# A change to a kernel

A Trainium2 kernel in raw Bass. Each change is traced through the code before it is run; then its result is given, and at the end why.

## The inputs

From the reference program:

~~~python
D_MODEL = 1024
BATCH = 1
SEQ = 1024
DEPTH = 1
DEC_BATCH = 8
DEC_SEQ = 1
PAST_LEN = 1024
PAGE_SIZE = 128
N_ADA = 6
EPS = 1e-6
NEG_INF = -1e30
ROPE_THETA = 500000.0
MLA_HEADS = 8
Q_LORA = 256
KV_LORA = 128
QK_NOPE = 64
QK_ROPE = 32
QK_DIM = QK_NOPE + QK_ROPE
V_HEAD = 64
LAT_DIM = KV_LORA + QK_ROPE
Q_BLOCK = 128
DIL_GROUPS = ((128, 1), (512, 4), (2048, 16))
N_DIL_GROUPS = 3
DIL_HEADS = 4
DIL_HEAD_DIM = 128
ROT_DIM = DIL_HEAD_DIM // 4
PEER_HEADS = 8
N_KEYS = 128
N_EXPERTS = N_KEYS * N_KEYS
PK_DIM = 256
PK_HALF = PK_DIM // 2
PEER_TOPK = 16
PEER_BLOCK = 256
O_KVL = Q_LORA
O_KR = O_KVL + KV_LORA
O_DIL = O_KR + QK_ROPE
O_GATE = O_DIL + 3 * N_DIL_GROUPS * DIL_HEADS * DIL_HEAD_DIM
IN_COLS = O_GATE + 2 * D_MODEL
MLA_OUT = MLA_HEADS * V_HEAD
DIL_OUT = DIL_HEADS * DIL_HEAD_DIM
kernel_name = 'hybrid_mla_dilated_peer_step'
~~~

The reference program's inputs, by name, type and shape:

~~~text
x_prompt: float32 [1, 1024, 1024]
x_sample: float32 [8, 1, 1024]
c_prompt: float32 [1, 1024]
c_sample: float32 [8, 1024]
cache_latent: float32 [1, 80, 128, 160]
state_dil0: float32 [1, 8, 128, 2, 4, 128]
state_dil1: float32 [1, 8, 512, 2, 4, 128]
state_dil2: float32 [1, 8, 1024, 2, 4, 128]
page_table: int32 [8, 8]
norm_mix_g: float32 [1, 1024]
norm_ffn_g: float32 [1, 1024]
w_ada: float32 [1, 1024, 6144]
b_ada: float32 [1, 6144]
w_in: float32 [1, 1024, 7072]
g_q_lora: float32 [1, 256]
g_kv_lora: float32 [1, 128]
w_uq: float32 [1, 256, 8, 96]
w_uk: float32 [1, 128, 8, 64]
w_uv: float32 [1, 128, 8, 64]
g_mla_qn: float32 [1, 96]
g_mla_kn: float32 [1, 96]
g_dil_qn: float32 [1, 128]
g_dil_kn: float32 [1, 128]
w_branch_mla: float32 [1, 512, 1024]
w_branch_dil: float32 [1, 512, 1024]
w_out: float32 [1, 1024, 1024]
w_pq: float32 [1, 1024, 2048]
sub_keys: float32 [1, 8, 2, 128, 128]
expert_u: float32 [1, 16384, 1024]
expert_v: float32 [1, 16384, 1024]
~~~

## The kernel

This version passes the check below. Parts that the changes do not touch are left out, as marked.

~~~python
from contextlib import ExitStack
import concourse.bass as bass
import math
import numpy as np
from concourse import mybir
F32 = mybir.dt.float32
F32R = mybir.dt.float32r
I32 = mybir.dt.int32
U32 = mybir.dt.uint32
BF16 = mybir.dt.bfloat16
ACT = mybir.ActivationFunctionType
ALU = mybir.AluOpType
AX = mybir.AxisListType
P = 128
D = 1024
KD = D // P
NPR = 1024
NSA = 8
# ... lines 19 to 22 left out
TILES = [(t * P, P) for t in range(NPR // P)] + [(NPR, NSA)]
EPS = 1e-6
NEG = -1e30
# ... lines 26 to 31 left out
NG, DH, DE = 3, 4, 128
GW = DH * DE
RH = 16
PAGE, NPAGE, PAST = 128, 8, 1024
PH, NK, TOPK = 8, 128, 16
EARLY, MIX_BATCHES = 2, 30
# ... lines 38 to 43 left out
class Steps:
# ... lines 45 to 52 left out
    def loop(self, i, per, first=0):
        self.base, self.per = self.n, per
        self.off = (i - first) * per if first else i * per
# ... lines 56 to 70 left out
def sub_slice(g, b, row0=0):
    first, step = sub_tokens(g, b)
    return slice(first - row0, first - row0 + step * (P - 1) + 1, step)
# ... lines 74 to 83 left out
def setup(nc, c, ctx, IN, OUT):
    def sem(name):
        return ctx.enter_context(nc.semaphore(name))
    def sb(name, shape, dt=F32):
        return ctx.enter_context(nc.sbuf_tensor(name, shape, dt))
    c.nc, c.IN, c.OUT = nc, IN, OUT
    c.psum = ctx.enter_context(nc.psum_tensor("banks", [P, 8, 512], F32))
    c.ps = [c.psum[:, i] for i in range(8)]
    c.vstep = Steps(sem("vector_step"))
# ... lines 93 to 98 left out
    c.dram = {}
    def scratch(name, shape):
        c.dram[name] = nc.dram_tensor(name, shape, F32, kind="Internal").ap()
    scratch("x1_dram", (P, KD, TOK))
    scratch("q_dil_sample", (NG, NSA * GW))
# ... lines 104 to 109 stand in the diff
    return [ctx.enter_context(c.nc.sbuf_tensor(name, shape, F32, side="right")) for name, shape in tensors.items()]
def same_place(c, ctx, shape, tensors, **side):
    found = []
    for name, dt in tensors[:-1]:
        with c.nc.sbuf_tensor(name, shape, dt, **side) as t:
            found.append(t)
    return found + [ctx.enter_context(c.nc.sbuf_tensor(tensors[-1][0], shape, tensors[-1][1], **side))]
# ... lines 117 to 128 left out
def add_bias(dve, c, first, products):
    tiles = slice(first * KD, (first + 2) * KD)
# ... lines 131 to 137 left out
def stage_ada_and_norm(c):
# ... lines 139 to 141 left out
    with ExitStack() as ctx:
# ... lines 143 to 145 left out
        sc, bT = c.silu_c, c.b_adaT
# ... lines 147 to 160 left out
        with nc.Block() as block:
# ... lines 162 to 200 left out
            def _(dve):
# ... lines 202 to 204 left out
                dve.tensor_tensor(sc[:], sig[:], cT[:], ALU.mult).then_inc(silu, 1)
# ... lines 206 to 227 left out
            def _(pe):
# ... lines 229 to 236 left out
                for n in range(NOW):
                    pe.wait_ge(w_in[n % SL], 16 * (n // SL + 1))
                    for k in range(KD):
                        ins = pe.matmul(out[:, n * (1 + NSA):(n + 1) * (1 + NSA)], w[n % SL][:, k, :],
                                        sc[:, k, :], start=(k == 0), stop=(k == KD - 1))
# ... lines 242 to 268 left out
def stage_mla_project(c):
    nc, IN, OUT = c.nc, c.IN, c.OUT
    HB = MH // 2
    NT = len(TILES)
    with ExitStack() as ctx:
# ... lines 274 to 292 left out
        A, B, KV, TR, KN, V, X0, X1 = c.ps
# ... lines 294 to 301 left out
        with nc.Block() as block:
            @block.sync
            def _(sp):
# ... lines 305 to 308 left out
                for i in range(4):
                    sp.wait_ge(lat_out[i], 16 * ((NT + 3 - i) // 4))
# ... lines 311 to 465 left out
            def _(dve):
# ... lines 467 to 516 left out
                dve.wait_ge(s["lat"], NT)
                dve.tensor_copy(c.lat_s[:], lat[(NT - 1) % 4][0:NSA, :])
def stage_attention(c, name, heads, width, QT, KT, V, span, finish, normed):
    nc = c.nc
    NT = NPR // P
# ... lines 522 to 530 left out
    with ExitStack() as ctx:
# ... lines 532 to 536 left out
        s = {t: c.sem(f"{name}_{t}") for t in "mm nmax exp turn copy pv out tile".split()}
        S = [c.ps[0:2], c.ps[2:4]]
# ... lines 539 to 560 left out
        with nc.Block() as block:
# ... lines 562 to 622 left out
            def _(dve):
                def maxima(u):
# ... lines 625 to 630 left out
                    at = (m0 % 4) * P
# ... lines 632 to 710 left out
def stage_mla_sample(c):
    nc, IN = c.nc, c.IN
    R = MH * NSA
# ... lines 714 to 716 left out
    M = P // 4
    with ExitStack() as ctx:
# ... lines 719 to 734 left out
        sc = sb("scores", [R, PAST + NSA])
# ... lines 736 to 741 left out
        s = {t: c.sem("ms_" + t) for t in ("prep qw kr tr trc kn sq red sc root inv invt invc new nmax "
                                           "exp norm pt ptc ctx ctxr ctxt ctxc out zero").split()}
        pages_in = [c.sem(f"ms_pages{b}") for b in range(NSA)]
        S = c.ps[6:8]
        with nc.Block() as block:
# ... lines 747 to 760 left out
            def _(pe):
# ... lines 762 to 781 left out
                for q in range(NQ):
# ... lines 783 to 795 left out
                    pe.matmul(S[half][0:R, :], qrz[:, b * R:(b + 1) * R], krT[q % 2][:, :],
                              start=False, stop=(b == NSA - 1)).then_inc(s["sc"], 1)
# ... lines 798 to 809 left out
                pe.transpose(c.ps[5][0:NSA, 0:R], sc[:, PAST:PAST + NSA], c.ident[0:R, 0:R]).then_inc(s["pt"], 1)
# ... lines 811 to 833 left out
            def _(act):
                def copies(q):
                    act.wait_ge(s["tr"], q + 1)
                    if q >= 2:
                        act.wait_ge(s["sc"], q - 1)
# ... lines 839 to 857 left out
                act.activation(sc[:], sc[:], ACT.Exp, bias=st[:, 0:1], accum_out=st[:, 1:2]).then_inc(s["exp"], 1)
# ... lines 859 to 867 left out
            def _(dve):
# ... lines 869 to 909 left out
                for i in range(2):
                    dve.wait_ge(s["sc"], 2 * NSA)
# ... lines 912 to 915 left out
                dve.tensor_reduce(st[:, 0:1], sc[:], AX.X, ALU.max, negate=True).then_inc(s["nmax"], 1)
                dve.wait_ge(s["exp"], 1)
                c.vstep(dve, dve.reciprocal(st[:, 2:3], st[:, 1:2]))
                dve.tensor_scalar(sc[:], sc[:], st[:, 2:3], None, ALU.mult).then_inc(s["norm"], 1)
# ... lines 920 to 1091 left out
class StoreOutput(Finish):
# ... lines 1093 to 1129 left out
    def sync(self, sp, o, s):
        for b in range(NPR // P):
            sp.wait_ge(s["out"], DH * (b + 1))
            sp.dma_start(self.c.dram["o_group"][self.g][sub_slice(self.g, b)], o[b % 2][:]).then_inc(self.used, 16)
        sp.wait_ge(self.used, self.per_tile * (NPR // P))
class StoreAndScore(StoreOutput):
# ... lines 1136 to 1163 left out
    def sync(self, sp, o, s):
        self.load(sp, 0)
        self.load(sp, 1)
        for b in range(NPR // P):
            sp.wait_ge(s["out"], DH * (b + 1))
            sp.dma_start(self.c.dram["o_group"][self.g][sub_slice(self.g, b)], o[b % 2][:]).then_inc(self.used, 16)
# ... lines 1170 to 1173 left out
class LastKeys:
# ... lines 1175 to 1177 left out
    def load_last(self, sp, room):
        g, n, step = NG - 1, P // 2, GROUPS[NG - 1][1]
        for i, landed in enumerate(self.landed):
            state = self.c.IN[f"state{g}"][2 * i:2 * i + 2, 0:step * (n - 1) + 1:step, 0:GW]
            for k in range(2):
                at = slice(k * n, (k + 1) * n)
                q = self.c.dram["q_dil_sample"][g, (2 * i + k) * GW:(2 * i + k + 1) * GW]
                sp.dma_start(room[at, 2 * i], state[k]).then_inc(landed, 16)
                sp.dma_start(room[at, 2 * i + 1], q.unsqueeze(0).to_broadcast([n, GW])).then_inc(landed, 16)
    def score_last(self, dve, i, room):
# ... lines 1188 to 1191 left out
        for k in range(2):
            at = slice(k * n, (k + 1) * n)
            ins = dve.tensor_reduce(c.scoresT[at, g, :, 2 * i + k], q[at].rearrange("p (h e) -> p h e", e=DE), AX.X, ALU.add)
        c.vstep(dve, ins)
class Combine(Finish):
    per_tile = 1
    turn_at = 3
    R, M, NT = DH * NSA, P // 4, NPR // P
# ... lines 1200 to 1207 left out
    def space(self, room, ctx):
        c, NT, R = self.c, self.NT, self.R
        at = 0
        flat = self.w[1][:].rearrange("p k n -> p (k n)")
        def take(*shape):
            nonlocal at
            n, at = math.prod(shape), at + math.prod(shape)
# ... lines 1215 to 1228 left out
        self.sc = sb("scores", [R, NG, P + NSA])
# ... lines 1230 to 1278 left out
    def after_output(self, dve, u, o, att):
# ... lines 1280 to 1308 left out
        if u == 13:
            dve.wait_ge(s["s_exp"], 1)
            c.vstep(dve, dve.reciprocal(self.st[0:R, 2:3], self.st[0:R, 1:2]))
            dve.tensor_scalar(self.sc[:], self.sc[:], self.st[0:R, 2:3], None, ALU.mult).then_inc(s["norm"], 1)
# ... lines 1313 to 1315 left out
    def mix(self, dve, b, o, att):
        c, s, x, e = self.c, self.s, self.x[b % 2], self.e[b % 2]
        dve.wait_ge(s["first"], b + 1)
# ... lines 1319 to 1332 left out
    def scaled(self, act, b):
# ... lines 1334 to 1339 left out
        ins.then_inc(s["first"], 1)
# ... lines 1341 to 1432 left out
def stage_mix(c):
    nc, IN = c.nc, c.IN
    KO, HP, G, NE = GW // P, 2 * PH, 2, EARLY * P
# ... lines 1436 to 1444 left out
    with ExitStack() as ctx:
# ... lines 1446 to 1457 left out
        sc, sc2 = (ring[:, 0, at:at + NE].rearrange("p (n e) -> p n e", e=NK) for at in (2 * NE, 3 * NE))
# ... lines 1459 to 1480 left out
        Q, S = c.ps[6], c.ps[7]
# ... lines 1482 to 1507 left out
        with nc.Block() as block:
            @block.sync
            def _(sp):
# ... lines 1511 to 1530 left out
                def keep(p):
                    for m in range(KD):
                        sp.wait_ge(s["out"], m + 1 if p == 0 else O1 + 2 * (m + 1))
                        sp.dma_start(c.dram["x1_dram"][:, m, own(p)], x[:, m, own(p)]).then_inc(s["stored"], 16)
# ... lines 1535 to 1571 left out
            def _(pool):
                pool.wait_ge(s["half_tile"], 1)
                for b in range(NB):
                    for j in range(G):
# ... lines 1576 to 1578 left out
                        at = c.expert0[:, b * G + j:b * G + j + 1]
# ... lines 1580 to 1583 left out
            def _(pe):
# ... lines 1585 to 1610 left out
                def projected(v):
# ... lines 1612 to 1615 left out
                    first = p * O1
# ... lines 1617 to 1635 left out
                def scores(n):
                    pe.wait_ge(s["q_copy"], n + 1)
                    if n:
                        pe.wait_ge(s["sc_copy"], n)
# ... lines 1640 to 1649 left out
                for u in range(S1, len(SUBS)):
                    gated(u)
                    if u == S1 + ROUTER_AT:
# ... lines 1653 to 1659 left out
                        for half, bank in enumerate((S, Q)):
                            pe.wait_ge(s["sc_copy"], HP)
# ... lines 1662 to 1669 left out
            def _(act):
# ... lines 1671 to 1703 left out
                def copied_scores(n):
# ... lines 1705 to 1707 left out
                    act.activation(sc, S[:, 0:NE].rearrange("p (t k) -> p t k", k=NK), ACT.Copy).then_inc(s["sc_copy"], 1)
# ... lines 1709 to 1760 left out
            def _(dve):
# ... lines 1762 to 1816 left out
                def picks(part):
                    if part < 4:
                        (pk.best_pairs if part % 2 == 0 else pk.indices)(dve, 0, part // 2)
                    if part == 1:
                        pk.experts(dve, 0, c.expert0, 0, PH // 2).then_inc(s["half_tile"], 1)
# ... lines 1822 to 1864 left out
                for z in range(len(SUBS) - S1):
# ... lines 1866 to 1869 left out
                    if z == ROUTER_AT:
                        for hp in range(HP):
                            dve.wait_ge(s["sc_copy"], hp + 1)
                            for part in range(4):
                                top16(part, hp)
                                dve.wait_ge(s["top"], hp * 4 + part + 1)
# ... lines 1876 to 1898 left out
class Picks:
    def __init__(self, c, ctx, order, name, expert, gate, space, axes=None):
# ... lines 1901 to 1905 left out
        self.best = sb("best", [P, PH, TOPK])
        self.besti = sb("besti", [P, PH, TOPK], U32)
# ... lines 1908 to 1913 left out
        self.axes = axes if axes is not None else sb("axes", [P, 2, PH, TOPK])
        self.st = sb("stats", [P, 2, PH])
        self.expert = expert or [c.expert0, sb("expert1", [P, PH * TOPK], U32)]
        self.gate = gate or [c.gate0] + [sb(f"gate{i}", [P, PH * TOPK]) for i in (1, 2)]
# ... lines 1918 to 1920 left out
    def best_pairs(self, dve, t, half):
        c, n = self.c, TILES[t][1]
        HH = PH // 2
# ... lines 1924 to 1926 left out
        for k in range(5):
            a0, na, nb = 2 ** k - 1, 2 ** k if k < 4 else 1, TOPK >> k
            shape = [n, HH, na, nb]
            ins = dve.tensor_tensor(C[0:n, :, k * TOPK:k * TOPK + na * nb].rearrange("p h (a b) -> p h a b", b=nb),
                                    c.top_of(t)[0][0:n, hs, 0, a0:a0 + na].unsqueeze(3).to_broadcast(shape),
                                    c.top_of(t)[0][0:n, hs, 1, 0:nb].unsqueeze(2).to_broadcast(shape), ALU.add)
# ... lines 1933 to 1936 left out
        for h in range(HH):
            dve.max_index(besti[0:n, h, 0:8], best[0:n, h, 0:8], C[0:n, h])
            ins = dve.match_replace(rest[0:n, h], best[0:n, h, 0:8], C[0:n, h], NEG)
# ... lines 1940 to 1943 left out
        for h in range(HH):
            ins = dve.max_index(besti[0:n, h, 8:16], best[0:n, h, 8:16], rest[0:n, h])
        c.vstep(dve, ins)
    def indices(self, dve, t, half):
        c, n = self.c, TILES[t][1]
        HH = PH // 2
# ... lines 1950 to 1955 left out
        c.vstep(dve, dve.tensor_copy(self.topf[0:n], c.top_of(t)[1][0:n, hs]))
# ... lines 1957 to 1972 left out
    def differences(self, dve, t):
# ... lines 1974 to 1976 left out
        dve.tensor_tensor(best[0:n], best[0:n], self.st[0:n, 0].unsqueeze(2).to_broadcast([n, PH, TOPK]),
                          ALU.subtract).then_inc(self.diff, 1)
    def exps(self, act, t):
        n = TILES[t][1]
        act.wait_ge(self.diff, self.order.index(t) + 1)
        act.activation(self.best[0:n], self.best[0:n], ACT.Exp).then_inc(self.exp, 1)
    def experts(self, dve, t, expert, first, heads):
        n = TILES[t][1]
        a = self.axes[0:n, :, first:first + heads].rearrange("p j h k -> p j (h k)")
        return dve.scalar_tensor_tensor(out=expert[0:n, first * TOPK:(first + heads) * TOPK], in0=a[:, 0],
                                        scalar=float(NK), in1=a[:, 1], op0=ALU.mult, op1=ALU.add)
    def finish(self, dve, t, gate, expert=None, first=0):
        c, n, at = self.c, TILES[t][1], self.order.index(t) + 1
        dve.wait_ge(self.exp, at)
        c.vstep(dve, dve.tensor_reduce(self.st[0:n, 0], self.best[0:n], AX.X, ALU.add))
        c.vstep(dve, dve.reciprocal(self.st[0:n, 1], self.st[0:n, 0]))
        ins = dve.tensor_tensor(gate[0:n].rearrange("p (h k) -> p h k", k=TOPK), self.best[0:n],
                                self.st[0:n, 1].unsqueeze(2).to_broadcast([n, PH, TOPK]), ALU.mult)
        if expert is not None:
            c.vstep(dve, ins)
            ins = self.experts(dve, t, expert, first, PH - first)
        ins.then_inc(self.done, 1)
        dve.wait_ge(self.done, at)
def stage_ffn(c):
    nc, IN, OUT = c.nc, c.IN, c.OUT
    HP = 2 * PH
    NT = len(TILES)
    NE = EARLY * P
    CL = (TOK - NE) // 2
    LATE = list(range(EARLY, NT))
    SPARSE, DENSE = [0, 1, 2, 3, 4, NT - 1], [5, 6, 7]
    NS = len(SPARSE)
    TAIL = NS - 1
    D0, ND = TILES[DENSE[0]][0], P * len(DENSE)
    G, RB = 2, 5
    RS = G * RB
    PER = PH * TOPK // G
    TAILB = PH * TOPK * NSA // P // G
    batches = [(i, b) for i in range(NS) for b in range(0 if i else MIX_BATCHES, TAILB if i == TAIL else PER)]
    first = [batches.index((i, 0 if i else MIX_BATCHES)) for i in range(NS)] + [len(batches)]
    ORDER = [1] + DENSE + [2, 3, 4, NT - 1]
    ON_PE = 2
    BP = first[ON_PE]
    DB = 3
    LATE_PER = 3
    PICK0, HOT0, HOTS = HP * LATE_PER + 3, HP * LATE_PER + 8, 3
    HALF0 = HP // 2 * LATE_PER + 12
    QUADS = ND // 4
    BQ = GBLK // 4
    DENSE0 = BP
# ... lines 2027 to 2031 left out
    PIECES |= {PICK0 + k - 2: (DENSE[0], k) for k in range(2, 5)}
    PIECES |= {PICK0 + at + 2 * k: (t, k) for t, at in zip(DENSE[1:], (4, 14)) for k in range(5)}
    PIECES |= {PICK0 + 27 + 3 * k: (2, k) for k in range(5)}
    PIECES |= {first[i + 1] - 12 + 2 * k: (SPARSE[i + 1], k) for i in range(ON_PE, TAIL - 1) for k in range(5)}
# ... lines 2036 to 2042 stand in the diff
        n, k = divmod(B - DENSE0, 3)
        return 2 * n + k if 0 <= 2 * n + k < NK and n >= 0 and k < 2 else None
    def quads_at(B):
        return range((B - HOT0) * HOTS, (B - HOT0 + 1) * HOTS) if HOT0 <= B < HOT0 + QUADS // HOTS else ()
    FEW, FEW_AT, MANY_AT = 3, HOT0 - 2, HOT0 + (QUADS - BQ) // HOTS + 6
    place = [B % FEW if FEW_AT <= B < MANY_AT else (B - (0 if B < FEW_AT else first[TAIL])) % RB for B in range(len(batches))]
    uses = [place[0:B + 1].count(place[B]) for B in range(len(batches))]
    last = [max((n for n in range(B) if place[n] == place[B]), default=None) for B in range(len(batches))]
    TURNS = [max(dense_at(B) or 0 for B in range(DENSE0, first[n + 1] + OUT_AT + 1)) for n in range(1, TAIL - 1)]
    with ExitStack() as ctx:
        sb = lambda t, shape, dt=F32: ctx.enter_context(nc.sbuf_tensor("ff_" + t, shape, dt))
        pk = Picks(c, ctx, ORDER, "pk_", None, None, None,
                   c.spare[:, 16 * P:18 * P].rearrange("p (j h k) -> p j h k", j=2, k=TOPK))
        ring = sb("rows", [P, RS, 2 * D])
        rows = [ring[:, i] for i in range(RS)]
        h_row = [sb(f"h_row{i}", [P, D]) for i in range(2)]
        acc = [c.acc0, sb("acc1", [P, D])]
# ... lines 2060 to 2065 stand in the diff
        ts = sb("tail_y", [P, KD, NSA])
        ownerT = sb("ownerT", [P, NSA])
        pick_t = sb("pick_tail", [P, TAILB * G], U32)
        gate_t = sb("gate_tail", [P, TAILB * G])
        room = sb("room", [P, NK * GBLK])
        part = lambda at, n: room[:, at:at + n]
        w = [part(i * D, D).rearrange("p (k e) -> p k e", e=P) for i in range(2)]
        transit = [part((4 + i) * D, D) for i in range(NS - 2)]
        keys = part(2 * D, HP * NK).rearrange("p (n e) -> p n e", e=NK)
        qT = [part(4 * D + i * 2 * CL, 2 * CL) for i in range(2)]
        sc = part(4 * D + 4 * CL, len(LATE) * NK).rearrange("p (n e) -> p n e", e=NK)
        sc2 = part(5 * D + 4 * CL, len(LATE) * NK).rearrange("p (n e) -> p n e", e=NK)
        second = ring[:, FEW * G:FEW * G + 4].rearrange("p r f -> p (r f)")
        stage = [t.rearrange("p (a n) -> p a n", n=GBLK) for t in (second, part(0, NK * GBLK))]
        u = [part(i * D, D).rearrange("p (k e) -> p k e", e=P) for i in range(4)]
        v = [part((4 + i) * D, D) for i in range(4)]
        hot1 = [c.h2[:, r, 0:4 * NK].rearrange("p (q e) -> p q e", e=NK) for r in range(RQ)]
        hot2 = [c.h2[:, RQ + r, 0:4 * NK].rearrange("p (q e) -> p q e", e=NK) for r in range(RQ)]
        pick_last = c.spare[:, DB * G * P + D:DB * G * P + D + P]
        pick_places = [c.h2[:, n, 4 * P:5 * P] for n in range(KD)] + [pick_last]
        pick = lambda j, at: pick_places[3 * j + at // P][:, at % P:at % P + 1]
# ... lines 2087 to 2093 left out
        w_in = [c.sem(f"ff_w_in{i}") for i in range(2)]
        u_in, v_in = ([c.sem(f"ff_{t}_in{i}") for i in range(4)] for t in "uv")
        h_out = [c.sem(f"ff_h_out{i}") for i in range(2)]
        g_part = [c.sem(f"ff_g_part{i}") for i in range(8)]
        g_in, g_out = ([c.sem(f"ff_{t}{i}") for i in range(2)] for t in ("g_in", "g_out"))
# ... lines 2099 to 2105 stand in the diff
        Y = [c.psum[:, 2 * j:2 * j + 2] for j in range(len(DENSE))]
        SD = c.psum[:, 6]
        TT = (T, SD)
        gate2 = c.mod[:, 5]
        gates = c.dram["gates_dram"]
        half_rows = [slice(h * 512, (h + 1) * 512) for h in range(2)]
        def x1_at(n):
            return (n % 3, n // 3 + 1) if n <= TAIL else (n - TAIL + 2, 1)
        def top16(dve, part, tiles, hp):
            T = lambda t, a: c.top_of(t)[0][0:TILES[t][1], hp // 2, hp % 2, a:a + 8]
# ... lines 2116 to 2121 stand in the diff
                    dve.max_index(I(t, 0), T(t, 0), sc[0:n, i])
                    ins = dve.match_replace(sc2[0:n, i], T(t, 0), sc[0:n, i], NEG)
                elif part == 2:
                    ins = dve.max(T(t, 8), sc2[0:n, i])
# ... lines 2126 to 2131 stand in the diff
                sp.dma_start(keys, IN["keysT"]).then_inc(s["keys_in"], 16)
                sp.dma_start(ownerT[:], IN["ownerT"]).then_inc(s["small_in"], 16)
                for n in range(HP):
                    if n >= 2:
                        sp.wait_ge(s["q_mm"], n - 1)
                    sp.dma_start(w[n % 2], IN["w_pq"][n]).then_inc(w_in[n % 2], 16)
                    if n == 1:
                        for i in range(2, NS):
                            t0, m = TILES[SPARSE[i]]
                            sp.wait_ge(s["h_copy"], i)
                            sp.dma_start(c.dram["h_rows"][t0:t0 + m], transit[i - 2][0:m]).then_inc(h_out[i % 2], 16)
                KL = QUADS // BQ - 1
                for k in range(KL):
                    sp.wait_ge(s["hot_copy"], (k + 1) * BQ)
                    sp.dma_start(gates[k].rearrange("p a n -> p (a n)"), stage[k % 2].rearrange("p a n -> p (a n)"))\
                      .then_inc(g_out[k % 2], 16)
                sp.wait_ge(s["hot_copy"], QUADS)
                for i in range(8):
                    cut = slice(i * NK // 8, (i + 1) * NK // 8)
# ... lines 2151 to 2153 left out
                def load_u(e):
                    if e < 4:
                        sp.wait_ge(g_part[e], 16)
                    else:
                        sp.wait_ge(s["s_mm"], e - 3)
# ... lines 2159 to 2161 left out
                for e in range(NK):
                    if e + 2 < NK:
                        load_u(e + 2)
                    if e % 2 == 0:
                        f = e // 2
                        if f >= 2:
                            sp.wait_ge(s["d_a"], e - 2)
                        sp.wait_ge(g_part[e * 8 // NK], 16)
# ... lines 2170 to 2174 left out
                    else:
                        sp.wait_ge(s["y_mm"], e - 3)
                    sp.dma_start(v[e % 4], IN["v"][e]).then_inc(v_in[e % 4], 16)
                    if e == TAIL_OUT:
                        sp.wait_ge(pk.done, len(ORDER))
                        sp.dma_start(c.dram["tail_pick"], pk.expert[TAIL % 2][0:NSA]).then_inc(s["tail_out"], 16)
                        sp.dma_start(c.dram["tail_gate"], pk.gate[TAIL % 2][0:NSA]).then_inc(s["tail_out"], 16)
                    if e == TAIL_BACK:
                        sp.wait_ge(s["tail_out"], 32)
                        for dst, src in ((pick_t, "tail_pick"), (gate_t, "tail_gate")):
                            sp.dma_start(dst[:], c.dram[src].rearrange("t (s g) -> (t s) g", g=TAILB * G))\
                                .then_inc(s["tail_in"], 16)
            @block.gpsimd
            def _(pool):
                for B, (i, b) in enumerate(batches):
                    t0, n = TILES[SPARSE[i]]
                    if b == 0 and 1 <= i < TAIL:
                        pool.wait_ge(pk.done, ORDER.index(SPARSE[i]) + 1)
# ... lines 2193 to 2196 left out
                    if last[B] in ON_VEC:
                        pool.wait_ge(s["early"], by_vec(last[B]) * G)
                    elif last[B] is not None and last[B] < BP:
                        pool.wait_ge(s["psum"], by_pe(last[B]))
                    elif last[B] is not None:
                        pool.wait_ge(s["sum"], (last[B] - BP + 1) * G)
                    picks = pick_t if i == TAIL else pk.expert[i % 2]
                    for j in range(G):
                        r = place[B] * G + j
                        at = picks[:, b * G + j:b * G + j + 1]
                        pool.indirect_dma_start(out=rows[r][:, :], out_offset=None, in_=IN["uv"][:, :],
                                                in_offset=bass.IndirectOffsetOnAxis(ap=at, axis=0))\
                            .then_inc(rows_in[r], 16)
                    if i == TAIL:
                        continue
                    if b == 10 and 1 <= i:
# ... lines 2213 to 2215 left out
                        pool.wait_ge(s["dot"], first[i])
                        src, dst = c.dram["h_rows"][t1:t1 + m], h_row[(i + 1) % 2]
# ... lines 2218 to 2225 left out
            def _(dve):
                def picks(t, part):
                    i = SPARSE.index(t) if t in SPARSE else None
# ... lines 2229 to 2231 left out
                        pk.differences(dve, t)
                    if part == 4:
                        pk.finish(dve, t, pk.gate[2 if i is None else i % 2], None if i is None else pk.expert[i % 2])
                pk.prepare(dve)
                def early_sums(B):
# ... lines 2237 to 2243 stand in the diff
                        if n:
                            dve.wait_ge(s["early"], n)
                        if fresh and j == 0:
                            ins = dve.tensor_scalar(y[:], v, weight, None, ALU.mult)
# ... lines 2248 to 2250 left out
                        ins.then_inc(s["early"], 1)
                def sums(B):
# ... lines 2253 to 2255 left out
                    for j in range(G):
# ... lines 2257 to 2261 left out
                        else:
                            dve.wait_ge(s["sum"], (B - BP) * G + j)
# ... lines 2264 to 2266 left out
                def add_out(n, t):
# ... lines 2268 to 2272 left out
                    for half in range(2):
                        dve.wait_ge(s["turn"], 2 * n + half + 1)
                        f = slice(half * KD // 2, (half + 1) * KD // 2)
                        if t == NT - 1:
# ... lines 2277 to 2284 left out
                for B, (i, b) in enumerate(batches):
                    if B in first[0:2]:
# ... lines 2287 to 2297 left out
                    if B - 1 in ON_VEC:
                        early_sums(B - 1)
                    hp, part = divmod(B - 3, LATE_PER)
                    if 0 <= hp < HP:
                        if part == 0:
                            dve.wait_ge(s["sc_copy"], hp + 1)
# ... lines 2304 to 2309 stand in the diff
                            dve.wait_ge(s["p_copy"], min(ORDER.index(t) - 1, len(DENSE)))
                        picks(t, part)
                    if B == TURN0:
                        add_out(0, SPARSE[0])
                    for q in quads_at(B):
                        if q % (P // 4) == 0:
                            dve.wait_ge(s["p_copy"], q // (P // 4) + 1)
                        if q >= RQ:
                            dve.wait_ge(s["hot_mm"], q - RQ + 1)
                        for k in range(4):
                            at = 4 * q + k
                            ins = dve.tensor_scalar(hot1[q % RQ][:, k], c.iota[:], pick(0, at), pick(2, at),
                                                    ALU.is_equal, ALU.mult)
                        ins.then_inc(s["hot1"], 1)
                        if q % 2:
                            continue
                        at, four = 4 * q, [P, 4, NK]
                        dve.tensor_tensor(hot2[q % RQ], c.iota[:].unsqueeze(1).to_broadcast(four),
                                          pick_places[3 + at // P][:, at % P:at % P + 4].unsqueeze(2).to_broadcast(four),
                                          ALU.is_equal).then_inc(s["hot2"], 1)
                    e = dense_at(B)
                    if e is not None:
                        dve.wait_ge(g_in[e // 2 % 2], 32 * (e // 4 + 1))
                        dve.wait_ge(s["d_gelu"], e + 1)
                        if e >= 2:
                            dve.wait_ge(s["y_mm"], e - 1)
                        dve.tensor_tensor(blocks(ad[e % 2]), blocks(ge[e % 2]), g2[e // 2 % 2][:, :, :, e % 2], ALU.mult)\
                           .then_inc(s["d_a"], 1)
                    if b == OUT_AT and 2 <= i < TAIL:
                        add_out(i - 1, SPARSE[i - 1])
                    if B > BP:
# ... lines 2341 to 2344 left out
                for k, t in enumerate(DENSE):
                    add_out(NS + k, t)
            @block.scalar
            def _(act):
                def queries(n, width, chunks):
                    if n >= 2:
                        act.wait_ge(s["sc_mm"], n - 1)
                    act.wait_ge(s["q_mm"], n + 1)
                    for i in range(chunks):
                        ins = act.activation(qT[n % 2][:, i * width:(i + 1) * width], Q[:, i, 0:width], ACT.Copy)
                    ins.then_inc(s["q_copy"], 1)
# ... lines 2356 to 2361 stand in the diff
                        m = min(4, full - i)
                        ins = act.activation(sc[:, i:i + m],
                                             S[:, i // 4, 0:m * NK].rearrange("p (t k) -> p t k", k=NK), ACT.Copy)
                    if full < len(tiles):
# ... lines 2366 to 2371 stand in the diff
                    act.wait_ge(s["dot"], B + 1)
                    act.activation(act_of[:, place[B]], dots[:, place[B]], ACT.Gelu).then_inc(s["gelu"], 1)
                    act.wait_ge(s["gelu"], B + 1)
                    for j in range(G):
# ... lines 2376 to 2378 left out
                    if i < ON_PE and B not in ON_VEC:
                        n = by_pe(B) - 1
                        act.wait_ge(s["a"], B + 1)
                        if n >= DB:
                            act.wait_ge(s["psum"], n - DB + 1)
# ... lines 2384 to 2386 left out
                def load_x1(n, t):
# ... lines 2388 to 2391 left out
                    act.dma_start(x1[k][:, :, 0:m], c.dram["x1_dram"][:, :, t0:t0 + m]).then_inc(x_in[k], 16)
# ... lines 2393 to 2397 left out
                def sum_copy(i):
                    act.wait_ge(s["psum"], by_pe(first[i + 1] - 1))
                    act.activation(acc[i][:].rearrange("p (a q) -> p a q", a=2), A, ACT.Copy).then_inc(s["accc"], 1)
                for k, i in enumerate(ROWS_ORDER):
                    n = TILES[SPARSE[i]][1]
                    for half in range(2):
# ... lines 2404 to 2406 left out
                        if half == 0:
                            ins.then_inc(s["d_turn"], 1)
                    ins.then_inc(s["h_copy"], 1)
                for B, (i, b) in enumerate(batches):
                    hp, part = divmod(B, LATE_PER)
                    if hp < HP and part == LATE_PER - 1:
                        if hp == 0:
                            for k in range(2):
                                act.wait_ge(h_out[k], 16 * (NS - 2) // 2)
                        queries(hp, CL, 2)
# ... lines 2417 to 2420 left out
                        store_out(i - 1, SPARSE[i - 1])
                    if i == TAIL - 1 and b in (40, 42):
                        n = TAIL - 1 + (b - 40) // 2
                        load_x1(n, SPARSE[n])
                    if b == 0 and 1 <= i <= ON_PE:
# ... lines 2426 to 2431 stand in the diff
                        k = DENSE.index(PIECES[B - 1][0])
                        act.wait_ge(s["p_mm"], k + 1)
                        for j in range(3):
                            ins = act.activation(pick_places[3 * j + k], T[:, j * P:(j + 1) * P], ACT.Copy)
                        ins.then_inc(s["p_copy"], 1)
                    for q in quads_at(B):
                        if q % 2 == 0:
                            continue
                        if q % (P // 4) == 1:
                            act.wait_ge(s["p_copy"], q // (P // 4) + 1)
                        if q >= RQ:
                            act.wait_ge(s["hot_mm"], q - RQ + 1)
# ... lines 2444 to 2446 left out
                        act.activation(hot2[q % RQ], hot2[q % RQ], ACT.Relu, scale=-1.0, bias=1.0)\
                           .then_inc(s["hot2_act"], 1)
                    for q in quads_at(B - 1):
                        if q % BQ == 0:
                            if q == 0:
                                act.wait_ge(s["psum"], by_pe(FEW_AT - 1))
                                act.wait_ge(s["early"], len(ON_VEC) * G)
                            elif q == BQ:
                                act.wait_ge(s["top"], 4 * HP)
                            else:
                                act.wait_ge(g_out[q // BQ % 2], 16 * (q // BQ // 2))
                        act.wait_ge(s["hot_mm"], q + 1)
                        at = 4 * (q % BQ)
                        act.activation(stage[q // BQ % 2][:, :, at:at + 4].rearrange("p a n -> p n a"),
                                       HB[q % QB].rearrange("p (n a) -> p n a", a=NK), ACT.Copy)\
                           .then_inc(s["hot_copy"], 1)
                    e = dense_at(B + 1)
                    if e is not None:
                        act.wait_ge(s["s_mm"], e + 1)
                        if e >= 2:
                            act.wait_ge(s["d_a"], e - 1)
                        act.activation(ge[e % 2], SD[:, 0:ND], ACT.Gelu).then_inc(s["d_gelu"], 1)
                act.wait_ge(s["sum"], (first[TAIL] - BP) * G)
                for j, t in enumerate(DENSE):
                    load_x1(NS + j, t)
                for j, t in enumerate(DENSE):
                    act.wait_ge(s["y_mm"], NK)
                    dst = rows[j][:, 0:D].rearrange("p (a q) -> p a q", a=2)
                    if j == 0:
                        act.wait_ge(s["sum"], (len(batches) - BP) * G)
                    act.activation(dst, Y[j], ACT.Copy).then_inc(s["d_out"], 1)
                for n, t in enumerate(SPARSE[TAIL - 1:] + DENSE):
# ... lines 2479 to 2482 left out
            def _(pe):
                def scores(n, tiles):
                    pe.wait_ge(s["q_copy"], n + 1)
                    if n:
                        pe.wait_ge(s["sc_copy"], n)
                    t00 = TILES[tiles[0]][0]
                    for i, t in enumerate(tiles):
                        t0, m = TILES[t]
                        ins = pe.matmul(S[0:m, i // 4, (i % 4) * NK:(i % 4 + 1) * NK], qT[n % 2][:, t0 - t00:t0 - t00 + m],
                                        keys[:, n % HP, :], start=True, stop=True)
                    ins.then_inc(s["sc_mm"], 1)
                def turn_out(n, t):
                    m = TILES[t][1]
                    if n < ON_PE:
                        pe.wait_ge(s["accc"], n + 1)
                    elif n < TAIL:
                        pe.wait_ge(s["sum"], (first[n + 1] - BP) * G)
                    elif n == TAIL:
                        pe.wait_ge(s["sum"], (len(batches) - BP) * G)
                        pe.wait_ge(s["small_in"], 16)
                    else:
                        pe.wait_ge(s["d_out"], n - TAIL)
# ... lines 2505 to 2518 left out
                for k, i in enumerate(ROWS_ORDER):
                    t0, n = TILES[SPARSE[i]]
                    for half in range(2):
                        if k:
                            pe.wait_ge(s["h_copy"] if half else s["d_turn"], k)
# ... lines 2524 to 2528 left out
                def late_queries(hp, k):
                    n = hp
# ... lines 2531 to 2539 left out
                def turn_picks(k):
                    pe.wait_ge(pk.done, ORDER.index(DENSE[k]) + 1)
# ... lines 2542 to 2546 left out
                    for j, src in enumerate((ax[:, 0], ax[:, 1], pk.gate[2][:])):
                        ins = pe.transpose(T[:, j * P:(j + 1) * P], src, c.ident[:, :])
                    ins.then_inc(s["p_mm"], 1)
                def hots(q):
                    pe.wait_ge(s["hot1"], q + 1)
                    pe.wait_ge(s["hot2_act"] if q % 2 else s["hot2"], q // 2 + 1)
                    if q >= QB:
                        pe.wait_ge(s["hot_copy"], q - QB + 1)
                    elif q == 0:
                        pe.wait_ge(s["sc_copy"], HP)
                    for k in range(4):
                        ins = pe.matmul(HB[q % QB][:, k * NK:(k + 1) * NK], hot2[q % RQ][:, k], hot1[q % RQ][:, k],
                                        start=True, stop=True)
                    ins.then_inc(s["hot_mm"], 1)
                for B, (i, b) in enumerate(batches[0:BP]):
                    hp, part = divmod(B, LATE_PER)
                    if hp < HP:
                        for k in ((0, 1, 2), (3, 4, 5), (6, 7))[part]:
                            late_queries(hp, k)
                        if part == LATE_PER - 1:
                            scores(hp, LATE)
                    if B - 1 in PIECES and PIECES[B - 1][1] == 4 and PIECES[B - 1][0] in DENSE:
                        turn_picks(DENSE.index(PIECES[B - 1][0]))
                    if B == TURN0:
                        turn_out(0, SPARSE[0])
                    if B not in ON_VEC:
                        n = by_pe(B) - 1
# ... lines 2574 to 2576 left out
                        if B + 1 == first[i + 1]:
                            pe.wait_ge(s["early"], by_vec(B) * G)
                            for half in range(2):
                                pe.matmul(A[:, half], c.ident[:, :], acc[i][:, half_rows[half]], start=False, stop=False)
                        for j in range(G):
                            r = place[B] * G + j
                            ends = dict(start=(B in first[0:ON_PE] and j == 0), stop=(B + 1 == first[i + 1] and j == G - 1))
# ... lines 2584 to 2586 left out
                        ins.then_inc(s["psum"], 1)
                    for q in quads_at(B):
                        hots(q)
                def dense_scores(e):
                    pe.wait_ge(u_in[e % 4], 16 * (e // 4 + 1))
                    if e:
                        pe.wait_ge(s["d_gelu"], e)
                    for k in range(KD):
                        ins = pe.matmul(SD[:, 0:ND], u[e % 4][:, k, :], hd[:, k, :], start=(k == 0), stop=(k == KD - 1))
                    ins.then_inc(s["s_mm"], 1)
                pe.wait_ge(s["hot_copy"], QUADS)
                dense_scores(0)
                for e in range(NK):
# ... lines 2600 to 2602 left out
                    pe.wait_ge(s["d_a"], e + 1)
                    if e == 0:
                        pe.wait_ge(s["accc"], ON_PE)
# ... lines 2606 to 2609 left out
                    ins.then_inc(s["y_mm"], 1)
# ... lines 2611 to 2617 left out
def build_program(nc, IN, OUT, upto=99, dbg=None):
    with ExitStack() as ctx:
# ... lines 2620 to 2625 left out
        with ExitStack() as outs, ExitStack() as early:
            at = 0
            def take(*shape):
                nonlocal at
                n, at = math.prod(shape[1:]), at + math.prod(shape[1:])
# ... lines 2631 to 2641 left out
            TOPS, KO = (len(TILES) - EARLY) * PH * 2 * TOPK, MH * VH // P
# ... lines 2643 to 2707 left out
        c.top_of = lambda t: (own[:, 0, t], own[:, 1, t].bitcast(U32)) if t < EARLY else (top[:, t - EARLY], topi[:, t - EARLY])
# ... lines 2709 to 2729 left out
def lay_out(x):
# ... lines 2731 to 2763 left out
    at = np.arange(P) // (P // NSA) == np.arange(NSA)[:, None]
# ... lines 2765 to 2802 left out
~~~

## The check

Each version is built for the chip and then run in the instruction-level simulator with its race detector on. The run must end, and the outputs must be finite and agree with the reference within bounds. A version can fail by a data race, a semaphore race, a deadlock, NaN or inf, wrong values, a read of memory that it has not written, or a refusal by the build. The simulator fills memory that was never written with NaN and refuses most reads of bytes that still belong to an earlier tile.

## Change 1, to the kernel above

~~~diff
--- before.py
+++ after.py
@@ -104,6 +104,7 @@
     scratch("o_group", (NG - 1, NPR, GW + 2 * DH))
     scratch("tail_gate", (NSA, PH * TOPK))
     scratch("h_rows", (TOK, D))
+    scratch("late_scores", (P, 3, 2 * PH, NK))
     scratch("gates_dram", (3 * P // GBLK, P, NK, GBLK))
     c.dram["tail_pick"] = nc.dram_tensor("tail_pick", (NSA, PH * TOPK), U32, kind="Internal").ap()
 def right_side(c, ctx, tensors):
@@ -2036,7 +2037,13 @@
     PIECES |= {first[TAIL] - 30 + 2 * k: (NT - 1, k) for k in range(5)}
     TAIL_OUT, TAIL_BACK = 118, 122
     ROWS_ORDER = [0] + list(range(2, NS)) + [1]
-    ON_VEC = list(range(LATE_PER, first[1] - 1, LATE_PER)) + list(range(first[1] + 2, HP * LATE_PER + 1, LATE_PER))
+    EVERY = 2
+    ON_VEC = [B for i in range(ON_PE) for B in range(first[i] + 1, min(first[i + 1] - 1, HP * LATE_PER), EVERY)]
+    KEPT = [3, 4, NT - 1]
+    CHUNK = 4
+    TOP_AT = {B0 + 2 * CHUNK * (hp // CHUNK) + hp % CHUNK: (n, hp)
+              for n, B0 in enumerate((first[2] + 4, first[3] + 4, first[4] + 2)) for hp in range(HP)}
+    LOAD_AT = {B - CHUNK: at for B, at in TOP_AT.items() if at[1] % CHUNK == 0}
     by_pe = lambda B: B + 1 - by_vec(B)
     by_vec = lambda B: len([n for n in ON_VEC if n <= B])
     def dense_at(B):
@@ -2060,6 +2067,8 @@
         x1 = [c.spare[:, DB * G * P:DB * G * P + D].rearrange("p (k n) -> p k n", n=P), c.h2[:, :, 3 * P:4 * P], c.h2[:, :, 4 * P:5 * P]]
         x1 += [rows[8 + i // 2][:, i % 2 * D:(i % 2 + 1) * D].rearrange("p (k n) -> p k n", n=P) for i in range(3)]
         diag = c.spare[:, 0:DB * G * P].rearrange("p (b j e) -> p b j e", j=G, e=P)
+        kept = c.spare[:, 0:CHUNK * NK].rearrange("p (h e) -> p h e", e=NK)
+        kept2 = c.spare[:, CHUNK * NK:(CHUNK + 1) * NK]
         dots = sb("dots", [P, RB, G])
         act_of = sb("gelu", [P, RB, G])
         a = sb("a", [P, RB, G])
@@ -2099,7 +2108,7 @@
         x_in, stored = ([c.sem(f"ff_{t}{i}") for i in range(6)] for t in ("x_in", "stored"))
         s = {n: c.sem("ff_" + n) for n in ("keys_in q_mm q_copy sc_mm sc_copy top small_in tail_out tail_in "
                                            "h_mm h_copy h_in dot gelu a diag psum accc sum turn half p_mm p_copy hot1 hot2 "
-                                           "hot_mm hot_copy s_mm d_gelu d_a y_mm d_out d_turn early hot2_act half_tile").split()}
+                                           "hot_mm hot_copy s_mm d_gelu d_a y_mm d_out d_turn early hot2_act half_tile kept_out kept_in kept_top").split()}
         Q, S, T = c.psum[:, 0:2], c.psum[:, 2:4], c.psum[:, 7]
         HB = [c.psum[:, i] for i in range(QB)]
         A = c.psum[:, 4:6]
@@ -2116,6 +2125,8 @@
             I = lambda t, a: c.top_of(t)[1][0:TILES[t][1], hp // 2, hp % 2, a:a + 8]
             for i, t in enumerate(tiles):
                 n = TILES[t][1]
+                if t in KEPT:
+                    continue
                 if part == 0:
                     ins = dve.max(T(t, 0), sc[0:n, i])
                 elif part == 1:
@@ -2126,6 +2137,15 @@
                 else:
                     ins = dve.max_index(I(t, 8), T(t, 8), sc2[0:n, i])
             ins.then_inc(s["top"], 1)
+        def kept_top16(dve, t, hp):
+            n = TILES[t][1]
+            of = lambda k, at: c.top_of(t)[k][0:n, hp // 2, hp % 2, at:at + 8]
+            x, y = kept[0:n, hp % CHUNK], kept2[0:n]
+            c.vstep(dve, dve.max(of(0, 0), x))
+            dve.max_index(of(1, 0), of(0, 0), x)
+            c.vstep(dve, dve.match_replace(y, of(0, 0), x, NEG))
+            c.vstep(dve, dve.max(of(0, 8), y))
+            dve.max_index(of(1, 8), of(0, 8), y).then_inc(s["kept_top"], 1)
         with nc.Block() as block:
             @block.sync
             def _(sp):
@@ -2237,7 +2257,7 @@
                     i = batches[B][0]
                     y = acc[i]
                     dve.wait_ge(s["a"], B + 1)
-                    fresh = i and B - LATE_PER not in ON_VEC
+                    fresh = i and B - EVERY not in ON_VEC
                     for j in range(G):
                         r, n = place[B] * G + j, (by_vec(B) - 1) * G + j
                         v, weight = rows[r][:, D:2 * D], a[:, place[B], j:j + 1]
@@ -2304,6 +2324,11 @@
                         for q in ((0,), (1,), (2, 3))[part]:
                             top16(dve, q, LATE, hp)
                             dve.wait_ge(s["top"], hp * 4 + q + 1)
+                    if B in TOP_AT:
+                        k, hp = TOP_AT[B]
+                        dve.wait_ge(s["kept_in"], 16 * ((k * HP + hp) // CHUNK + 1))
+                        kept_top16(dve, KEPT[k], hp)
+                        dve.wait_ge(s["kept_top"], k * HP + hp + 1)
                     if B in PIECES:
                         t, part = PIECES[B]
                         if part == 1 and ORDER.index(t) > 1:
@@ -2356,6 +2381,7 @@
                 def scores(n, tiles):
                     if n:
                         act.wait_ge(s["top"], 4 * n)
+                        act.wait_ge(s["kept_out"], 32 * n)
                     act.wait_ge(s["sc_mm"], n + 1)
                     full = len([t for t in tiles if TILES[t][1] == P])
                     for i in range(0, full, 4):
@@ -2366,6 +2392,10 @@
                         at = full % 4 * NK
                         ins = act.activation(sc[0:NSA, full], S[0:NSA, full // 4, at:at + NK], ACT.Copy)
                     ins.then_inc(s["sc_copy"], 1)
+                    act.wait_ge(s["sc_copy"], n + 1)
+                    k = LATE.index(KEPT[0])
+                    act.dma_start(c.dram["late_scores"][:, 0:2, n], sc[:, k:k + 2]).then_inc(s["kept_out"], 16)
+                    act.dma_start(c.dram["late_scores"][0:NSA, 2, n], sc[0:NSA, len(LATE) - 1]).then_inc(s["kept_out"], 16)
                 def weights(B):
                     i, b = batches[B]
                     gt = gate_t if i == TAIL else pk.gate[i % 2]
@@ -2426,6 +2456,15 @@
                         sum_copy(i - 1)
                     if hp < HP and part == LATE_PER - 1:
                         scores(hp, LATE)
+                    if B in LOAD_AT:
+                        k, hp0 = LOAD_AT[B]
+                        n = TILES[KEPT[k]][1]
+                        if k or hp0:
+                            act.wait_ge(s["kept_top"], k * HP + hp0)
+                        else:
+                            act.wait_ge(s["psum"], by_pe(BP - 1))
+                            act.wait_ge(s["kept_out"], 32 * HP)
+                        act.dma_start(kept[0:n], c.dram["late_scores"][0:n, k, hp0:hp0 + CHUNK]).then_inc(s["kept_in"], 16)
                     if B in PIECES and PIECES[B][1] == 3:
                         pk.exps(act, PIECES[B][0])
                     if B - 1 in PIECES and PIECES[B - 1][1] == 4 and PIECES[B - 1][0] in DENSE:
~~~

### Trace

1. The diff in order:
- `late_scores`: a DRAM scratch of (128, 3, 16, 128) F32.
- `ON_VEC` goes from every third batch to `EVERY = 2`; `KEPT`, `CHUNK`, `TOP_AT`, `LOAD_AT` are added.
- `kept`, `kept2`: views of `c.spare` columns 0:512 and 512:640.
- Semaphores `kept_out`, `kept_in`, `kept_top`.
- `top16` skips tiles 3, 4, 8; `kept_top16` ranks one head of one kept tile.
- `fresh` uses `EVERY`.
- DVE batch loop: at `TOP_AT`, wait `kept_in`, rank, wait `kept_top`.
- ACT `scores`: a wait on `kept_out`, then two DMAs from `sc` to DRAM.
- ACT batch loop: at `LOAD_AT`, a DMA from DRAM to `kept`.

2. Constants. PER = 8*16/2 = 64 and MIX_BATCHES = 30, so i=0 has 34 batches. `first` = 0, 34, 98, 162, 226, 290, and the tail adds 4 (294 in all). BP = 98, HP = 16, HP*LATE_PER = 48, HOT0 = 56, FEW_AT = 54.

3. Is the new `ON_VEC` consistent? For i=0, range(1, 33, 2) gives 1..31, 16 entries; for i=1, range(35, 48, 2) gives 35..47, 7 entries. Batches 0, 34, 33 and 97 stay on PE, so `start=(B in first[0:ON_PE] and j == 0)` and the closing batch still run there. `fresh` at B=35: 33 is not in the list, so acc[1] is begun by a multiply; at 37, 35 is in the list, so it accumulates. At B=33 PE waits `early` for 32, produced by `early_sums(31)` in DVE iteration 32; at B=97 it waits for 46. The pool's reuse wait selects `early` or `psum` by the same lists. This closes by the counts.

4. Do the deferred rankings come before their readers? Tile 3: heads at B = 102..105, 110..113, 118..121, 126..129; its pieces start at first[3]-12 = 150. Tile 4: 166..169 up to 190..193; pieces at 214. Tile 8: 228..231 up to 252..255; pieces at 260. All are earlier on the same DVE stream, and each ranking ends with a wait on `kept_top`. Closed.

5. Does `kept` collide with `diag`? `diag` is spare 0:768, so both new views lie inside it; x1[0] begins at 768 and the axes at 2048. The first load is at B = 98, after `act.wait_ge(s["psum"], by_pe(BP - 1))`, which covers PE's last read of `diag`. `sum_copy(1)` already makes the same wait in iteration 98, so the new one adds no cycle. Closed for the printed users of spare.

6. Are the loads counted? They are at 98, 106, 114, 122, then 162.., then 224... The load at 106 waits `kept_top` 4, reached in DVE iteration 105; the DVE at 110 waits `kept_in` 32. The last waits are `kept_top` 44 and `kept_in` 192. A load is issued only after the previous one was waited for, so two never share the count in flight. No semaphore race, and ACT waits only on earlier DVE work.

7. Operations of `kept_top16`: max, max_index, match_replace and max are separated by `vstep` where the next reads their result. The first `max_index` has no increment, but the last instruction on the same in-order DVE carries `kept_top`. `kept2` is written by match_replace before it is read. For tile 8 all views use 8 rows, as the load does. No fault here.

8. Shapes of the stores. `LATE` = 2..8, so k = 1 and `sc[:, 1:3]` is [128, 2, 128], matching `[:, 0:2, n]`; `sc[0:8, 6]` matches `[0:8, 2, n]`. `act.wait_ge(s["sc_copy"], n + 1)` precedes both, so the DMAs read finished scores. Every element loaded later was written, and the first load waits `kept_out` for 512. Legal and defined.

9. When may `sc` be overwritten? `scores(n)` waits `kept_out` for 32*n, so n=1 waits 32 and n=15 waits 480. The pair issued by `scores(15)`, at ACT iteration 47, brings the count to 512. The only wait for 512 is in `LOAD_AT` at B = 98. Does anything write those bytes between 47 and 98?

10. `sc = part(4 * D + 4 * CL, ...)` with CL = (1032-256)/2 = 388: room columns 5648..6543. The stored tiles occupy 5776..6031 and, in eight rows, 6416..6543. `stage[1]` is `part(0, NK * GBLK)`, the whole of `room`, so it includes them. ACT writes it at `stage[q // BQ % 2][:, :, at:at + 4]`, stepping over all 128 blocks of `room`.

11. The first such write is q = BQ. The views `u` and `v` fill 8192 columns, consistent with GBLK = 64 and BQ = 16; then q = 16 is in quads_at(61), thus ACT iteration 62. Its guard is `elif q == BQ: act.wait_ge(s["top"], 4 * HP)`. That covers the DVE's reads of `sc`. It says nothing of the DMAs of `scores(15)`; before the change no DMA read `sc`. The next wait, `hot_mm`, is from PE and does not pass through `kept_out` at 512.

12. Could ACT's own order serve? The DMA is issued from ACT, but its read runs on the SDMA engines; the Trainium skill states that the completion semaphore is the ordering a kernel author has for a DMA's data. No wait on a value above 480 stands between. Later HWDGE DMAs on the ACT queue give no completion order either, since none of them is waited for before iteration 62, and DVE's `top` does not descend from `kept_out`. In time about fifteen batches pass, so values would probably be right; ordering is still missing.

13. Weighing: the new ranking, `diag` reuse and counts close. The last head's two stores read `sc` with nothing ordering them before ACT's copy into `stage[1]`. The accesses overlap in bytes on every schedule, so the race detector should report a read by DMA against a write by ACT. The forecast is a data race.

Verdict before the run: it fails with a data race (chance of passing: 7 in 100).

### Result

The version failed with a data race.

~~~text
RaceCondition: Single-core race (core 0)
WRITE(ff_room) without proper synchronization with prior op READ(ff_room) that updates ff_kept_out to 512, but this WRITE only waited on ff_kept_out >= 480. The prior op is SDMA packets on HWDGE queue of Activation (qActDynamicHW) engines 0,1,2,3,4,5,6,7 (#38 on engine 0).
Prior Instruction I-26290 : ACT DMACopy out=[dt.float32@late_scores_set+6016:[[6144, 8], [1, 128]]] in=[dt.float32@ff_room_set+6416:[[8192, 8], [1, 128]]] queue=qActDynamicHW mode=Copy oob_is_err=True cce_op=AluOpType.bypass single_packet=False ant_dge_precooked=True  update:S[ff_kept_out]+=16
Current Instruction I-26540 : ACT Activation wait:S[ff_hot_mm]>=17 out=[dt.float32@ff_room_set:[[8192, 128], [1, 4], [64, 128]]] in=[dt.float32@banks_set:[[4096, 128], [1, 512]], 0, 1, 0] func=ActivationFunctionType.Copy  update:S[ff_hot_copy]++1
~~~

## Trying a fix

Steps 9 to 13 found it: I-26290 is the eight-row store of `scores(15)`, taking `ff_kept_out` to 512, and I-26540 is the first copy into `stage[1]`, covered only to 480. The `q == BQ` guard must also wait for all `32 * HP`.

~~~diff
--- before.py
+++ after.py
@@ -2493,4 +2493,5 @@
                             elif q == BQ:
                                 act.wait_ge(s["top"], 4 * HP)
+                                act.wait_ge(s["kept_out"], 32 * HP)
                             else:
                                 act.wait_ge(g_out[q // BQ % 2], 16 * (q // BQ // 2))
~~~

All 32 stores are issued by ACT iteration 47, so 512 is reachable well before iteration 62 and the wait adds no cycle. Later writes to `room` by `load_u` and the `v` loads follow `hot_copy`, so they inherit the order. The remaining risk is a fault that the first race hid, perhaps in the reuse of `c.spare` by `kept` or in the denser `ON_VEC`; the printed lines and counts show none. Chance of passing: 85 in 100.

The patched version passed the check.

The run confirms that the added wait removes the reported race and that no second fault showed in the simulator; the patched version was not run on a chip. It cures the fault. ACT gives up only the freedom to begin `stage[1]` before the last stores have landed. The `v` loads follow `sp.wait_ge(s["hot_copy"], QUADS)` on SP; for the `u` loads the claim rests partly on left-out lines, because the line of `load_u` that issues the DMA is not printed. No further place to mend shows.

## Why change 1 failed

The rule, from the Trainium skill's DMA page, is that a DMA's full completion count is what shows that all its data has landed. A compute engine that will overwrite the source is therefore safe once it is ordered after that count; issuing the DMA earlier from the same engine does not do it. Before the change `act.wait_ge(s["top"], 4 * HP)` sufficed, because the DVE was the only printed reader of `sc`. A chip has the same missing order and could store overwritten scores. With about fifteen batches between, damage there is unlikely but possible (not run).

The trace in hindsight. The forecast was right. Step 11 decided it, on the addresses of step 10 and the counts of step 9. Step 12 put one point too broadly: the last `top` counts do descend from `kept_out` up to 480, because `scores(15)` waits for it, and only the last pair of stores is outside them.

Step 11 inferred GBLK = 64 from the size of `u` and `v`, since its line is left out; the message's stride of 64 over 128 blocks confirms it. Step 7 relied on `vstep` ordering, whose body is left out, and step 5 on the printed users of `c.spare`. The patched version passed with only the added wait, so the simulator raised nothing against the `kept` loads, the new `ON_VEC` or the late ranking. The trace named no second fault.

To carry over. When a change adds a DMA that reads an existing buffer, find every later writer of those bytes through any overlapping view, and check that it is ordered after the last transfer's read, not only after the transfers counted inside the loop. For a compute engine's write a wait for the full completion count gives this, its own or one that it already follows.
